# A change to a kernel

A Trainium2 kernel in raw Bass. Each change is traced through the code before it is run; then its result is given, and at the end why.

## The inputs

From the reference program:

~~~python
D_MODEL = 1024
BATCH = 1
SEQ = 256
DEPTH = 2
HEAD_DIM = 64
D_FF = 2816
MACARON_WEIGHT = 0.5
NORM_EPS = 1e-6
QBLK = 128
GATHER_QBLK = 16
NEG_INF = -1e30
FORCE_SCORE = 1e9
REL_BUCKETS = 32
REL_MAX_DIST = 1024
A_SLOT = 0
C_SLOT = 8
D_SLOT = 16
REL_SLOTS = 24
A_HEADS = 8
A_KV_HEADS = 2
A_WINDOW = 128
B_HEADS = 8
MLA_Q_RANK = 256
MLA_KV_RANK = 128
MLA_NOPE = 64
MLA_ROPE = 32
MLA_V = 64
ROPE_THETA = 10000.0
C_HEADS = 8
C_KV_HEADS = 2
CMP_BLOCK = 32
CMP_STRIDE = 16
CMP_HIDDEN = 256
SEL_BLOCK = 64
SEL_TOPK = 8
NSA_WINDOW = 256
D_HEADS = 8
MOBA_BLOCK = 256
MOBA_TOPK = 3
AB_COLS = (A_HEADS * HEAD_DIM, A_KV_HEADS * HEAD_DIM, A_KV_HEADS * HEAD_DIM, MLA_Q_RANK, MLA_KV_RANK, MLA_ROPE)
CD_COLS = (C_HEADS * HEAD_DIM,) + (C_KV_HEADS * HEAD_DIM,) * 6 + (3 * C_HEADS,) + (D_HEADS * HEAD_DIM,) * 3
AB_OUT = A_HEADS * HEAD_DIM + B_HEADS * MLA_V
CD_OUT = C_HEADS * HEAD_DIM + D_HEADS * HEAD_DIM
kernel_name = 'hybrid_swa_mla_nsa_moba_macaron'
def setup_inputs(seed: int = 0) -> dict:
    key = jax.random.key(seed)
    keys = iter(jax.random.split(key, 64))
    def normal(shape, scale):
        return scale * jax.random.normal(next(keys), shape, jnp.float32)
    def dense(fan_in, fan_out):
        return normal((fan_in, fan_out), fan_in ** -0.5)
    def gain(n):
        return 1.0 + normal((n,), 0.05)
    def add_ffn(d, prefix):
        d[prefix + '_pre'] = gain(D_MODEL)
        d[prefix + '_post'] = gain(D_MODEL)
        d[prefix + '_wg'] = dense(D_MODEL, D_FF)
        d[prefix + '_wu'] = dense(D_MODEL, D_FF)
        d[prefix + '_wd'] = dense(D_FF, D_MODEL)
    d = {}
    d['x'] = normal((BATCH, SEQ, D_MODEL), 1.0)
    d['rel_bias_table'] = normal((REL_BUCKETS, REL_SLOTS), 0.3)
    add_ffn(d, 'l0_ffn1')
    d['l0_mix_pre'] = gain(D_MODEL)
    d['l0_mix_post'] = gain(D_MODEL)
    d['l0_w_in'] = dense(D_MODEL, sum(AB_COLS))
    d['l0_sinks'] = normal((A_HEADS,), 0.5)
    d['l0_mla_q_norm'] = gain(MLA_Q_RANK)
    d['l0_mla_w_uq'] = dense(MLA_Q_RANK, B_HEADS * (MLA_NOPE + MLA_ROPE))
    d['l0_mla_kv_norm'] = gain(MLA_KV_RANK)
    d['l0_mla_w_ukv'] = dense(MLA_KV_RANK, B_HEADS * (MLA_NOPE + MLA_V))
    d['l0_w_out'] = dense(AB_OUT, D_MODEL)
    add_ffn(d, 'l0_ffn2')
    add_ffn(d, 'l1_ffn1')
    d['l1_mix_pre'] = gain(D_MODEL)
    d['l1_mix_post'] = gain(D_MODEL)
    d['l1_w_in'] = dense(D_MODEL, sum(CD_COLS))
    d['l1_nsa_pe_k'] = normal((CMP_BLOCK, HEAD_DIM), 0.3)
    d['l1_nsa_pe_v'] = normal((CMP_BLOCK, HEAD_DIM), 0.3)
    d['l1_nsa_wk1'] = dense(CMP_BLOCK * HEAD_DIM, CMP_HIDDEN)
    d['l1_nsa_wk2'] = dense(CMP_HIDDEN, HEAD_DIM)
    d['l1_nsa_wv1'] = dense(CMP_BLOCK * HEAD_DIM, CMP_HIDDEN)
    d['l1_nsa_wv2'] = dense(CMP_HIDDEN, HEAD_DIM)
    d['l1_w_out'] = dense(CD_OUT, D_MODEL)
    add_ffn(d, 'l1_ffn2')
    return d
def setup_inputs(seed=0):
    import zlib
    import numpy as np
    out = dict(_drawn_inputs(seed))
    spreads = {}
    factors = {'l0_sinks': 7.022,
     'l0_ffn2_post': 3.419,
     'l1_ffn1_post': 3.712,
     'l1_nsa_pe_k': 5.097,
     'l1_ffn2_pre': 2.966,
     'l1_ffn2_post': 4.397,
     'l1_mix_post': 3.24}
    for name, (base, spread) in spreads.items():
        noise = np.random.default_rng([zlib.crc32(name.encode()), seed]).standard_normal(out[name].shape)
        drawn = base * np.exp(spread * noise) if base else spread * noise
        out[name] = jnp.asarray(drawn.astype(out[name].dtype))
    for name, factor in factors.items():
        out[name] = (out[name] * factor).astype(out[name].dtype)
    return out
~~~

## The kernel

This version passes the check below. Parts that the changes do not touch are left out, as marked.

~~~python
import math
from contextlib import ExitStack
import numpy as np
import concourse.bass as bass
from concourse import mybir
F32 = mybir.dt.float32
F32R = mybir.dt.float32r
ALU = mybir.AluOpType
ACT = mybir.ActivationFunctionType
AX = mybir.AxisListType.X
P = 128
SEQ = 256
TILES = SEQ // P
D = 1024
KD = D // P
DFF = 2816
# ... lines 17 to 19 left out
HEADS = 8
BUCKETS, SLOTS, MAX_DIST = 32, 24, 1024
MLA_Q, MLA_KV, NOPE, ROPE = 256, 128, 64, 32
MLA_K = NOPE + ROPE
CMP_BLOCK, CMP_STRIDE, CMP_HID = 32, 16, 256
NCMP = (SEQ - CMP_BLOCK) // CMP_STRIDE + 1
CPAD = 16
CROW = 32
FB = 256
FBLOCKS = DFF // FB
FC = FB // P
PEEL = 3
MAIN = KD * 512
DOWN = FC * D
FFNS = ("l0_ffn1", "l0_ffn2", "l1_ffn1", "l1_ffn2")
STAGES = ("l0_ffn1", "l0_mix", "l0_ffn2", "l1_ffn1", "l1_mix", "l1_ffn2")
MIX0_BLOCKS = ((512, 512), (1024, 160), (0, 512))
MIX1_BLOCKS = ((512, 512), (0, 512), (1024, 280), "l1_nsa_wk1", "l1_nsa_wv1", (1304, 512), (1816, 512), (2328, 512))
# ... lines 38 to 47 left out
def trunk(nc, a, out):
# ... lines 49 to 55 left out
    total_blocks = n
# ... lines 57 to 70 left out
    TURNS = {name: i for i, name in enumerate(("norm0", "norm1", "out0", "norm2", "norm3", "norm4", "out1", "norm5"))}
    proj_base = {"w_in0": 0, "up": 2 * len(MIX0_BLOCKS), "w_in1": 2 * len(MIX0_BLOCKS) + 4}
    rstd_base, n = {}, 0
    for name, k in [("pre0", 2), ("post0", 2), ("pre1", 2), ("lat", 4), ("post1", 2), ("pre2", 2), ("post2", 2),
                    ("pre3", 2), ("post3", 2), ("pre4", 2), ("post4", 2), ("pre5", 2), ("post5", 2)]:
        rstd_base[name] = n
        n += k
    n_rstd = n
    ss_of, n = {}, 0
# ... lines 80 to 85 left out
    ATT = {"swa": 0, "mla": 1, "slc": 2, "win": 3, "moba": 4}
    UNITS = TILES * HEADS
    OUT_BEFORE = {"swa": 0, "mla": 2, "slc0": 4, "slc": 6, "win": 8, "moba": 10, "end": 12}
    LAG_T, LAG_V = 3, 5
    G_PRE, G_Q, G_KV, G_PEK, G_PEV, G_ROWS = 0, 48, 50, 51, 67, 83
    with ExitStack() as ctx:
        def sb(name, shape, dt=F32):
            return ctx.enter_context(nc.sbuf_tensor(name, shape, dt))
        def sem(name):
            return ctx.enter_context(nc.semaphore(name))
        ps = ctx.enter_context(nc.psum_tensor("ps", [P, 8, 512], F32))
# ... lines 97 to 99 left out
        raw_down = sb("raw_down", [P, DOWN])
        down_hi = sb("down_hi", [P, DOWN], F32R)
        down_lo = sb("down_lo", [P, DOWN], F32R)
        x = sb("x", [P, TILES, D])
        xn = sb("xn", [P, TILES, D])
        xt_hi = sb("xt_hi", [P, KD, SEQ], F32R)
        xt_lo = sb("xt_lo", [P, KD, SEQ], F32R)
        gpost = sb("gpost", [P, D])
        h = sb("h", [P, TILES, FB])
# ... lines 109 to 117 stand in the diff
        causal = sb("causal", [P, SEQ])
        cmp_off = sb("cmp_off", [P, TILES, CPAD])
        cmp_ok = sb("cmp_ok", [P, TILES, CPAD])
        grows = sb("grows", [G_ROWS, P])
        gcol = sb("gcol", [P, G_ROWS])
# ... lines 123 to 125 left out
        sumsq = sb("sumsq", [P, n_ss])
        meansq = sb("meansq", [P, n_rstd])
        rstd = sb("rstd", [P, n_rstd])
# ... lines 129 to 138 left out
        w2k = sb("w2k", [P, 2, 2, HEAD])
        w2v = sb("w2v", [P, 2, HEAD])
# ... lines 141 to 146 stand in the diff
        attn = raw_down[:, :].rearrange("p (t c) -> p t c", t=TILES)
        latent = val2[:, :, :, :].rearrange("p t a c -> p t (a c)")[:, :, 0:MLA_KV + ROPE]
# ... lines 149 to 174 left out
        x_landed = [sem("x_landed0"), sem("x_landed1")]
        first_landed = [sem("first_landed0"), sem("first_landed1")]
        small_landed, gains_landed = sem("small_landed"), sem("gains_landed")
        main_landed = [sem("main_landed0"), sem("main_landed1")]
        down_landed = sem("down_landed")
# ... lines 180 to 186 stand in the diff
        y_scaled, x_new = sem("y_scaled"), sem("x_new")
        xt_ready, xt_h, xt_done = sem("xt_ready"), sem("xt_h"), sem("xt_done")
        prep_ready, prep_done = sem("prep_ready"), sem("prep_done")
        t_ready, t_hi, t_done = sem("t_ready"), sem("t_hi"), sem("t_done")
        gu_ready, silu_done, h_ready = sem("gu_ready"), sem("silu_done"), sem("h_ready")
        ht_ready, ht_h, ht_l = sem("ht_ready"), sem("ht_h"), sem("ht_l")
        rows_step = sem("rows_step")
        proj_ready, proj_out = sem("proj_ready"), sem("proj_out")
# ... lines 195 to 216 left out
        def wait_block_used(eng, n, g=lambda c, k: c):
# ... lines 218 to 221 left out
            if s in FFNS:
                eng.wait_ge(gu_ready, g(2 * (FFNS.index(s) * FBLOCKS + m + 1), 2))
            elif s == "l0_mix":
# ... lines 225 to 239 stand in the diff
                return [lambda b: b[:, n % 2, 0:1536], lambda b: b[:, n % 2, 1536:2560]]
            width = 512
            if 0 <= m < len(MIX0_BLOCKS):
                width = MIX0_BLOCKS[m][1]
            m = n - first_block["l1_mix"]
            if 0 <= m < len(MIX1_BLOCKS) and not isinstance(MIX1_BLOCKS[m], str):
                width = MIX1_BLOCKS[m][1]
            def part(half_no):
                lo, hi = half_no * MAIN // 2, (half_no + 1) * MAIN // 2
# ... lines 249 to 251 left out
            return buf[:, 1024 * i:1024 * i + 480].rearrange("p (m g c) -> p m g c", m=16, g=2)
        def cmp_view(t):
# ... lines 254 to 263 stand in the diff
            return ps[:, 6 + job % 2, 0:SEQ]
        def t_bank_two(job):
            return ps[:, 6 + job % 2, :].rearrange("p (k t) -> p k t", k=2)
        @block.sync
        def _(sp):
            def ffn_main(w, j, n):
                cols = bass.ds(j * FB, FB) if not isinstance(j, int) else slice(j * FB, (j + 1) * FB)
                dst = raw[:, n % 2, :].rearrange("p (k two c) -> p k two c", two=2, c=FB)
# ... lines 272 to 365 left out
            def step(ins):
                steps[0] += 1
                ins.then_inc(const_step, 1)
                pool.wait_ge(const_step, steps[0])
# ... lines 370 to 462 left out
        def _(act):
# ... lines 464 to 467 left out
            def load_gpost(s):
                act.dma_start(gpost[:, :], bass.AP(tensor=a[f"{s}_post"].tensor, offset=0, ap=[[0, P], [1, D]]))\
                   .then_inc(gpost_landed, 16)
            def split_main(n, g=lambda c, k: c):
                if n > 0:
                    act.wait_ge(main_landed[n % 2], g(landed_value(n), 32))
                wait_block_used(act, n - 2, g)
                for i, part in enumerate(pieces(n)):
                    if n == 0:
                        act.wait_ge(first_landed[i], 32)
                    act.activation(part(w_hi), part(raw), ACT.Copy).then_inc(main_hi, 1)
            def turned_hi(name, t, gain=None):
                base = TURNS[name]
                for i, group in enumerate(XT_GROUPS):
# ... lines 482 to 508 stand in the diff
                    act.wait_ge(gu_ready, g(2 * (d0 + jc) + t + 1, 2))
                    if d0 + jc >= 1:
                        act.wait_ge(ht_ready, g(d0 + jc, 1))
                    r = rstd_base[f"pre{s_no}"] + t
                    if isinstance(jc, int) and jc == 0:
                        act.wait_ge(rstd_ready, r + 1)
# ... lines 515 to 526 stand in the diff
                        down_rows(jc, part, g)
                def step(jc, g, ahead):
                    if jc >= 1:
                        behind(jc - 1, g)
                    silu(jc, 0, g)
                    if ahead:
                        split_main(n0 + jc + 1, g)
                    silu(jc, 1, g)
                def fixed(c, k):
# ... lines 536 to 540 left out
                if later:
                    later()
# ... lines 543 to 554 stand in the diff
                    act.wait_ge(rstd_ready, r + 1)
                    act.wait_ge(proj_ready, j0 + t + 1)
                    for dst, src in copies(t):
                        act.activation(dst, src, ACT.Copy, scale=rstd[:, r:r + 1]).then_inc(proj_out, 1)
            def exps(*names):
                base = UNITS * ATT[names[0]]
                for u in range(base, base + UNITS * len(names)):
# ... lines 562 to 565 left out
                    act.activation(prob_slot(u)[:, 0:keys], prob_slot(u)[:, 0:keys], ACT.Exp,
                                   bias=low[:, u:u + 1], scale=-1.0, accum_out=total[:, u:u + 1]).then_inc(probs_ready, 1)
                    if u < UNITS and n % HEADS == HEADS - 1:
# ... lines 569 to 575 stand in the diff
            def load_first_bias():
# ... lines 577 to 585 stand in the diff
                                          (stage[:, t, 0:256], ps[:, 4 + t, 256:512])])
            split_main(n0 + 2)
# ... lines 588 to 614 left out
            for t in range(TILES):
                act.wait_ge(proj_ready, j0 + 2 + t + 1)
                scale = rstd[:, lat + 2 + t:lat + 3 + t]
                for b in range(2):
# ... lines 619 to 621 left out
                    act.activation(val[:, t, 256 * b:256 * b + 256].rearrange("p (h c) -> p h c", h=4),
                                   kv[:, :, NOPE:2 * NOPE], ACT.Copy, scale=scale).then_inc(proj_out, 1)
# ... lines 624 to 626 left out
            load_gpost("l0_mix")
# ... lines 628 to 643 stand in the diff
                                          (val2[:, t, 0, :], ps[:, 4 + t, 384:512])])
            split_main(n0 + 2)
            for i, z in enumerate((zk, zv)):
                act.wait_ge(t_done, job_base["kvc"] + i + 1)
                act.activation(z_part(down_hi, i), z, ACT.Copy).then_inc(z_hi, 1)
# ... lines 649 to 673 left out
            act.wait_ge(pv_ready, UNITS * len(ATT))
# ... lines 675 to 685 stand in the diff
                return pe.matmul(dst, lhs, rhs, start=start, stop=stop, skip_group_check=True)
            def three(dst, lhs_hi, lhs_lo, rhs_hi, rhs_lo, start, stop):
                mm(dst, lhs_hi, rhs_hi, start, False)
                mm(dst, lhs_hi, rhs_lo, False, False)
                return mm(dst, lhs_lo, rhs_hi, False, stop)
# ... lines 691 to 696 left out
            def turn_pairs(name, source, count):
                for k in range(count):
                    bank = t_bank(job_base[name] + k)
# ... lines 700 to 702 left out
                           for i in range(2) for t in range(TILES)])
# ... lines 704 to 714 stand in the diff
                    if s_no == 0:
# ... lines 716 to 729 stand in the diff
                    ins = three(ps[:, bank, 0:width], xt_hi[:, k, t * P:(t + 1) * P], xt_lo[:, k, t * P:(t + 1) * P],
                                main_view(w_hi, n, k, width), main_view(w_lo, n, k, width), k == 0, k == KD - 1)
# ... lines 732 to 748 stand in the diff
                        pe.wait_ge(ht_l, g(d0 + jc, 1))
                    for c in range(FC):
                        for t in range(TILES):
# ... lines 752 to 777 stand in the diff
                if aside:
                    aside()
# ... lines 780 to 785 left out
                with pe.Fori(0, (FBLOCKS - PEEL) // 2 - 1) as i:
                    for q in range(2):
# ... lines 788 to 790 left out
                        down(PEEL + q - 1, looped)
                        turn_h(PEEL + q, looped)
# ... lines 793 to 811 stand in the diff
                count = UNITS * len(parts)
# ... lines 813 to 838 left out
                for n in range(count + LAG_V):
                    if n < count:
                        scores(base + n)
                    if LAG_T <= n < count + LAG_T:
# ... lines 843 to 852 stand in the diff
            pe.transpose(ps[:, 3, 0:8], grows0, ident[0:8, 0:8]).then_inc(prep_ready, 1)
# ... lines 854 to 894 left out
            for i, src in enumerate((mla_q, mla_k)):
# ... lines 896 to 898 left out
                for hh in range(0, HEADS, 2):
                    if i == 0 and hh == 0:
                        pe.wait_ge(head_out, OUT_BEFORE["mla"])
                    turn_two(job_base["mla"] + (HEADS * i + hh) // 2, lambda t, k: src[:, t, hh + k, :], rows=MLA_K)
            pe.wait_ge(t_done, job_base["mla"] + 8)
# ... lines 904 to 912 stand in the diff
            j0 = proj_base["w_in1"]
# ... lines 914 to 988 left out
            attention(("slc", lambda hh: qk[:, hh, :], lambda hh: qk[:, 8, :],
                       lambda kt, hh: val2[:, kt, 0, HEAD * (hh // 4):HEAD * (hh // 4) + HEAD]),
                      ("win", lambda hh: qk[:, hh, :], lambda hh: qk[:, 9, :],
                       lambda kt, hh: val2[:, kt, 1, HEAD * (hh // 4):HEAD * (hh // 4) + HEAD]),
# ... lines 993 to 1001 stand in the diff
            outs = [0]
            shares = [0]
            def split_main(n, hi=None, which=(0, 1)):
                for i in which:
                    part = pieces(n)[i]
                    dve.wait_ge(main_hi, (2 * n + 1 if hi is None else hi) + i)
                    dve.tensor_tensor(part(w_lo), part(raw), part(w_hi).bitcast(F32), ALU.subtract).then_inc(main_lo, 1)
            def turned_lo(name, t, gain=None, chunks=range(KD)):
                for k in chunks:
                    group = next(group for group in XT_GROUPS if k in group)
                    if k == group[0]:
                        dve.wait_ge(xt_h, 16 * TURNS[name] + 8 * t + group[-1] + 1)
# ... lines 1014 to 1022 stand in the diff
                for k in range(count):
                    job = job_base[name] + k
                    dve.wait_ge(t_ready, job + 1)
                    dve.tensor_scalar(dst(k), t_bank(job), scale, None, ALU.mult).then_inc(t_done, 1)
# ... lines 1027 to 1035 left out
            def turned_by_group(name):
                heads = qk[:, 0:HEADS, :].rearrange("p (i k par) c -> p i par k c", i=2, par=2)
# ... lines 1038 to 1062 stand in the diff
                n0, d0 = first_block[STAGES[s_no]], u * FBLOCKS
                def mul(jc, t, g):
                    dve.wait_ge(silu_done, g(2 * (d0 + jc) + t + 1, 2))
                    r = rstd_base[f"pre{s_no}"] + t
                    dve.scalar_tensor_tensor(h[:, t, :], ps[:, 4 + t, FB:2 * FB], rstd[:, r:r + 1], h[:, t, :],
# ... lines 1068 to 1080 stand in the diff
                        down_rows(jc, part, g)
                def step(jc, g, ahead):
                    if jc >= 1:
                        behind(jc - 1, g)
                    mul(jc, 0, g)
                    if ahead:
                        split_main(n0 + jc + 1, hi=g(2 * (n0 + jc + 1) + 1, 2))
                    mul(jc, 1, g)
                def fixed(c, k):
                    return c
                step(0, fixed, True)
                if aside:
                    aside()
                step(1, fixed, True)
# ... lines 1095 to 1104 stand in the diff
                dve.wait_ge(share_step, shares[0])
            def attention(*parts):
# ... lines 1107 to 1141 left out
            def finish_plain(name, col, extra=None, gate_no=None, add=False):
                def finish(t):
# ... lines 1144 to 1157 left out
                    if add:
                        ins = dve.tensor_tensor(branch, head_bank(t), weights, ALU.mult)
# ... lines 1160 to 1167 left out
            def make_rows():
# ... lines 1169 to 1175 left out
                for b, first, last in BUCKET_RANGES:
                    width = last - first + 1
                    dve.tensor_copy(bias_rows[:, P - 1 + first:P + last],
                                    neg_table[:, b:b + 1].to_broadcast([SLOTS, width])).then_inc(rows_step, 1)
                dve.wait_ge(rows_step, N_ROWS - 1)
                dve.memset(bias_rows[0:HEADS, 2 * P - 1:ROW], BIG).then_inc(rows_step, 1)
                dve.tensor_scalar(neg_sinks[:, :], sinks[:, :], -1.0, None, ALU.mult).then_inc(neg_sinks_ready, 1)
            pre_norm(0, 0)
# ... lines 1184 to 1190 stand in the diff
            turned_plain("ka", 1, lambda k: qk[:, 8, :])
            for k in range(3):
                job = job_base["lat"] + k
                dve.wait_ge(t_hi, k + 1)
                dve.scalar_tensor_tensor(lat_lo[:, k, :], t_bank(job), gcol[:, G_Q + k:G_Q + k + 1],
                                         lat_hi[:, k, :].bitcast(F32), ALU.mult, ALU.subtract).then_inc(t_done, 1)
# ... lines 1197 to 1203 left out
            for i, (dst, scale) in enumerate(((mla_qt, -MLA_K ** -0.5), (mla_kt, 1.0))):
                if i == 0:
                    split_main(n0 + 4, which=(0,))
                for hh in range(0, HEADS, 2):
                    job = job_base["mla"] + (HEADS * i + hh) // 2
                    dve.wait_ge(t_ready, job + 1)
                    dve.tensor_scalar(dst[0:MLA_K, hh:hh + 2, :], t_bank_two(job)[0:MLA_K, :, :], scale, None, ALU.mult)\
# ... lines 1211 to 1226 stand in the diff
            for i, z in enumerate((zk, zv)):
                job = job_base["kvc"] + i
                dve.wait_ge(t_ready, job + 1)
                pe_cols = gcol[:, (G_PEK, G_PEV)[i]:(G_PEK, G_PEV)[i] + 16]
                for par in range(2):
                    for g in range(2):
                        rows = slice(64 * par, 64 * par + 64)
                        src = t_bank(job)[64 * g:64 * g + 64, :]
                        src = bass.AP(tensor=src.tensor, offset=src.offset + par,
                                      ap=[list(src.ap[0]), [2, 16], [CMP_STRIDE, NCMP]])
                        ins = dve.tensor_tensor(z[rows, :, g, :], src, spread(pe_cols[rows, :], [64, 16, NCMP]), ALU.add)
# ... lines 1238 to 1311 left out
            attention(("slc", lambda hh, keys: bias_of_slot(hh, keys), finish_plain("slc", 0, gate_no=1, add=True)),
                      ("win", lambda hh, keys: bias_of_slot(hh, keys), finish_plain("win", 0, gate_no=2, add=True)),
                      ("moba", lambda hh, keys: bias_of_slot(HEADS + hh, keys), finish_plain("moba", 512)))
# ... lines 1315 to 1324 stand in the diff
    return np.concatenate([np.cos(angle), np.sin(angle)], axis=1).astype(np.float32)
_INS = ["x", "rel_bias_table"]
# ... lines 1327 to 1346 left out
~~~

## The check

Each version is built for the chip and then run in the instruction-level simulator with its race detector on. The run must end, and the outputs must be finite and agree with the reference within bounds. A version can fail by a data race, a semaphore race, a deadlock, NaN or inf, wrong values, a read of memory that it has not written, or a refusal by the build. The simulator fills memory that was never written with NaN and refuses most reads of bytes that still belong to an earlier tile.

## Change 1, to the kernel above

~~~diff
--- before.py
+++ after.py
@@ -109,9 +109,10 @@
         ht_hi = sb("ht_hi", [P, FC, SEQ], F32R)
         ht_lo = sb("ht_lo", [P, FC, SEQ], F32R)
         bias = sb("bias", [P, 2 * HEADS, SEQ])
-        qk = sb("qk", [P, 10, SEQ])
-        val = sb("val", [P, TILES, 512])
-        val2 = sb("val2", [P, TILES, 2, P])
+        with nc.sbuf_tensor("end_hi", [P, DOWN], F32R) as end_hi, nc.sbuf_tensor("end_lo", [P, DOWN], F32R) as end_lo, \
+                nc.sbuf_tensor("end_ht", [P, 2, FC, SEQ], F32R) as end_ht:
+            pass
+        heads = sb("heads", [P, 2 * DOWN])
         logit = sb("logit", [P, 3, SEQ])
         probt = sb("probt", [P, 3, SEQ])
         ident = sb("ident", [P, P])
@@ -141,6 +142,10 @@
         hid = sb("hid", [P, 2, 2 * NCMP])
         ROW = SEQ + P
         rows_dram = nc.dram_tensor("bias_rows", [SLOTS, ROW], F32, kind="Internal").ap()
+        qk = heads[:, 0:10 * SEQ].rearrange("p (s c) -> p s c", s=10)
+        val = heads[:, 10 * SEQ:14 * SEQ].rearrange("p (t c) -> p t c", t=TILES)
+        val2 = heads[:, 14 * SEQ:16 * SEQ].rearrange("p (t a c) -> p t a c", t=TILES, a=2)
+        end_ht_hi, end_ht_lo = end_ht[:, 0, :, :], end_ht[:, 1, :, :]
         grows0 = probt[0:8, 0, 0:P]
         stage = xn
         bias_rows = logit[0:SLOTS, :, :].rearrange("p t c -> p (t c)")[:, 0:ROW]
@@ -180,7 +185,8 @@
         gpost_landed = sem("gpost_landed")
         rows_stored, bias_landed = sem("rows_stored"), sem("bias_landed")
         main_hi, main_lo = sem("main_hi"), sem("main_lo")
-        d_hi, d_lo, down_used = sem("d_hi"), sem("d_lo"), sem("down_used")
+        d_hi, d_lo = sem("d_hi"), sem("d_lo")
+        end_ready, end_h, end_l = sem("end_ready"), sem("end_h"), sem("end_l")
         const_step = sem("const_step")
         ss_ready, ms_ready, rstd_ready = sem("ss_ready"), sem("ms_ready"), sem("rstd_ready")
         y_ready = sem("y_ready")
@@ -225,15 +231,15 @@
                 if m <= len(MIX0_BLOCKS):
                     eng.wait_ge(proj_ready, 2 * (m + 1) + (2 if m == len(MIX0_BLOCKS) else 0))
                 else:
-                    eng.wait_ge(y_ready, 4 + 2 * (m - len(MIX0_BLOCKS)))
+                    eng.wait_ge(y_ready, 4 + 3 + (m - len(MIX0_BLOCKS) - 1))
             elif m >= len(MIX1_BLOCKS):
-                eng.wait_ge(y_ready, 16 + 2 * (m - len(MIX1_BLOCKS) + 1))
+                eng.wait_ge(y_ready, 16 + 3 + (m - len(MIX1_BLOCKS)))
             elif isinstance(MIX1_BLOCKS[m], str):
                 eng.wait_ge(hid_ready, m - 2)
             else:
                 eng.wait_ge(proj_ready, proj_base["w_in1"] + 2 * (m + 1 if m < 3 else m - 1))
         def y_value(s_no, t, part):
-            return 4 * s_no + (2 * t + part if STAGES[s_no] in FFNS else 2 * part + t) + 1
+            return 4 * s_no + 2 * t + part + 1
         def pieces(n):
             m = n - first_block["l0_mix"]
             if m == len(MIX0_BLOCKS):
@@ -254,10 +260,10 @@
             return hid_rows[:, t, :, :, 0:CPAD].rearrange("p g a c -> p (g a) c")
         def spread(ap, shape):
             return ap.unsqueeze(len(ap.shape)).to_broadcast(shape)
-        def xt_bank(t, k):
+        def xt_bank(name, t, k):
             i = next(i for i, group in enumerate(XT_GROUPS) if k in group)
             at = k - XT_GROUPS[i][0]
-            return ps[:, (4 if t == 0 else 0) + i, at * P:(at + 1) * P]
+            return ps[:, (4 if t == 0 or name.startswith("out") else 0) + i, at * P:(at + 1) * P]
         def down_part(buf, part):
             return buf[:, :].rearrange("p (c n) -> p c n", c=FC)[:, :, part * 512:part * 512 + 512]
         def t_bank(job):
@@ -482,27 +488,43 @@
                     act.wait_ge(xt_ready, 8 * base + 4 * t + i + 1)
                     for k in group:
                         kw = {} if gain is None else {"scale": gcol[:, gain + k:gain + k + 1]}
-                        act.activation(xt_hi[:, k, t * P:(t + 1) * P], xt_bank(t, k), ACT.Copy, **kw).then_inc(xt_h, 1)
-            def pre_norm(s_no):
-                if s_no == 0:
-                    act.wait_ge(prep_done, 1)
-                for t in range(TILES):
-                    turned_hi(f"norm{s_no}", t, gain=8 * s_no)
-                    if s_no == 0 and t == 0:
-                        split_main(0)
-                    r = ss_of[rstd_base[f"pre{s_no}"] + t]
-                    act.activation(xn[:, t, :], x[:, t, :], ACT.Square, accum_out=sumsq[:, r:r + 1]).then_inc(ss_ready, 1)
+                        act.activation(xt_hi[:, k, t * P:(t + 1) * P], xt_bank(name, t, k), ACT.Copy, **kw)\
+                           .then_inc(xt_h, 1)
+            def x_squares(s_no, t):
+                r = ss_of[rstd_base[f"pre{s_no}"] + t]
+                act.activation(xn[:, t, :], x[:, t, :], ACT.Square, accum_out=sumsq[:, r:r + 1]).then_inc(ss_ready, 1)
+            def first_norm():
+                act.wait_ge(prep_done, 1)
+                turned_hi("norm0", 0, gain=0)
+                split_main(0)
+                x_squares(0, 0)
+                turned_hi("norm0", 1, gain=0)
+                x_squares(0, 1)
+                load_gpost(STAGES[0])
+            def y_squares(s_no, t):
+                for part in range(2):
+                    act.wait_ge(y_ready, y_value(s_no, t, part))
+                    if t == 1:
+                        act.wait_ge(y_scaled, 4 * s_no + part + 1)
+                    r = ss_of[rstd_base[f"post{s_no}"] + t] + part
+                    act.activation(ps[:, ((4, 7), (0, 1))[t][part], :], ps[:, 2 * t + part, :], ACT.Square,
+                                   accum_out=sumsq[:, r:r + 1]).then_inc(ss_ready, 1)
+            def join(s_no, meanwhile):
+                y_squares(s_no, 0)
+                more = s_no + 1 < len(STAGES)
                 if STAGES[s_no] in FFNS:
-                    load_gpost(STAGES[s_no])
-            def post_squares(s_no):
-                for t in range(TILES):
-                    for part in range(2):
-                        act.wait_ge(y_ready, y_value(s_no, t, part))
-                        if t == 1:
-                            act.wait_ge(y_scaled, 4 * s_no + part + 1)
-                        r = ss_of[rstd_base[f"post{s_no}"] + t] + part
-                        act.activation(ps[:, (6, 0)[t] + part, :], ps[:, 2 * t + part, :], ACT.Square,
-                                       accum_out=sumsq[:, r:r + 1]).then_inc(ss_ready, 1)
+                    meanwhile()
+                if more:
+                    turned_hi(f"norm{s_no + 1}", 0, gain=8 * (s_no + 1))
+                if STAGES[s_no] not in FFNS:
+                    meanwhile()
+                y_squares(s_no, 1)
+                if more:
+                    x_squares(s_no + 1, 0)
+                    turned_hi(f"norm{s_no + 1}", 1, gain=8 * (s_no + 1))
+                    x_squares(s_no + 1, 1)
+                    if STAGES[s_no + 1] in FFNS:
+                        load_gpost(STAGES[s_no + 1])
             def ffn(u, s_no, aside=None, later=None):
                 n0, d0 = first_block[STAGES[s_no]], u * FBLOCKS
                 def silu(jc, t, g):
@@ -515,12 +537,17 @@
                     act.activation(h[:, t, :], ps[:, 4 + t, 0:FB], ACT.Silu, scale=rstd[:, r:r + 1]).then_inc(silu_done, 1)
                 def turned_h(jc, g):
                     act.wait_ge(ht_ready, g(d0 + jc + 1, 1))
-                    dst = xt_hi[:, 0:FC, :] if jc == FBLOCKS - 1 else ht_hi[:, :, :]
-                    act.activation(dst, ps[:, 6, :].rearrange("p (c t) -> p c t", c=FC), ACT.Copy).then_inc(ht_h, 1)
+                    act.activation(ht_hi[:, :, :], ps[:, 6, :].rearrange("p (c t) -> p c t", c=FC), ACT.Copy)\
+                       .then_inc(ht_h, 1)
+                def turned_end(t):
+                    act.wait_ge(*((end_ready, u + 1), (ht_ready, d0 + FBLOCKS))[t])
+                    src = ps[:, 6, :].rearrange("p (c t) -> p c t", c=FC)[:, :, t * P:(t + 1) * P]
+                    act.activation(end_ht_hi[:, :, t * P:(t + 1) * P], src, ACT.Copy).then_inc((end_h, ht_h)[t], 1)
                 def down_rows(jc, part, g):
                     if part == 0:
                         act.wait_ge(down_landed, g(16 * (d0 + jc + 1), 16))
-                    act.activation(down_part(down_hi, part), down_part(raw_down, part), ACT.Copy).then_inc(d_hi, 1)
+                    dst = end_hi if isinstance(jc, int) and jc == FBLOCKS - 1 else down_hi
+                    act.activation(down_part(dst, part), down_part(raw_down, part), ACT.Copy).then_inc(d_hi, 1)
                 def behind(jc, g):
                     turned_h(jc, g)
                     for part in range(2):
@@ -543,12 +570,15 @@
                 with act.Fori(0, (FBLOCKS - PEEL) // 2) as i:
                     for q in range(2):
                         step(2 + q, lambda c, k, i=i: c + (2 * k if k != 32 else 32) * i, True)
-                step(FBLOCKS - 1, fixed, n0 + FBLOCKS < total_blocks)
-                act.wait_ge(down_used, 2 * (d0 - u + FBLOCKS - 2) + 1)
-                down_rows(FBLOCKS - 1, 0, fixed)
-                turned_h(FBLOCKS - 1, fixed)
-                act.wait_ge(down_used, 2 * (d0 - u + FBLOCKS - 1))
-                down_rows(FBLOCKS - 1, 1, fixed)
+                behind(FBLOCKS - 2, fixed)
+                silu(FBLOCKS - 1, 0, fixed)
+                if n0 + FBLOCKS < total_blocks:
+                    split_main(n0 + FBLOCKS)
+                turned_end(0)
+                for part in range(2):
+                    down_rows(FBLOCKS - 1, part, fixed)
+                silu(FBLOCKS - 1, 1, fixed)
+                join(s_no, lambda: turned_end(1))
             def project_out(j0, s_no, copies):
                 for t in range(TILES):
                     r = rstd_base[f"pre{s_no}"] + t
@@ -569,7 +599,7 @@
                         act.wait_ge(sink_added, t + 1)
                         cols = slice(HEADS * t, HEADS * (t + 1))
                         act.activation(sink_exp[:, cols], sink_exp[:, cols], ACT.Exp).then_inc(sink_done, 1)
-            pre_norm(0)
+            first_norm()
             def store_rows():
                 act.wait_ge(rows_step, N_ROWS)
                 act.dma_start(rows_dram[:, :], bias_rows).then_inc(rows_stored, 16)
@@ -577,9 +607,7 @@
                 act.wait_ge(rows_stored, 16)
                 load_bias(0, HEADS)
             ffn(0, 0, store_rows, load_first_bias)
-            post_squares(0)
             n0 = first_block["l0_mix"]
-            pre_norm(1)
             j0 = proj_base["w_in0"]
             split_main(n0 + 1)
             project_out(j0, 1, lambda t: [(stage[:, t, 768:1024], ps[:, 4 + t, 0:256]),
@@ -628,16 +656,10 @@
             load_bias(HEADS, 2 * HEADS)
             for t in range(TILES):
                 turned_hi("out0", t)
-            split_main(n0 + 6)
-            post_squares(1)
-            pre_norm(2)
+            join(1, lambda: split_main(n0 + 6))
             ffn(1, 2)
-            post_squares(2)
-            pre_norm(3)
             ffn(2, 3)
-            post_squares(3)
             n0 = first_block["l1_mix"]
-            pre_norm(4)
             j0 = proj_base["w_in1"]
             split_main(n0 + 1)
             project_out(j0, 4, lambda t: [(stage[:, t, 512:896], ps[:, 4 + t, 0:384]),
@@ -675,11 +697,8 @@
             load_gpost("l1_mix")
             for t in range(TILES):
                 turned_hi("out1", t)
-            split_main(n0 + 10)
-            post_squares(4)
-            pre_norm(5)
+            join(4, lambda: split_main(n0 + 10))
             ffn(3, 5)
-            post_squares(5)
         @block.tensor
         def _(pe):
             def mm(dst, lhs, rhs, start, stop):
@@ -704,11 +723,11 @@
             def turn_four(name, at):
                 for i in range(2):
                     turn_two(job_base[name] + i, lambda t, k: stage[:, t, at + (2 * i + k) * P:at + (2 * i + k + 1) * P])
-            def turn_whole(src, t, before=lambda k: None):
+            def turn_whole(src, t, name, before=lambda k: None):
                 for group in XT_GROUPS:
                     before(group[-1])
                     for k in group:
-                        ins = pe.transpose(xt_bank(t, k), src[:, t, k * P:(k + 1) * P], ident[:, :])
+                        ins = pe.transpose(xt_bank(name, t, k), src[:, t, k * P:(k + 1) * P], ident[:, :])
                     ins.then_inc(xt_ready, 1)
             def turn_x(s_no, t):
                 def x_is_new(k):
@@ -716,14 +735,13 @@
                         pe.wait_ge(x_landed[t], 16)
                     else:
                         pe.wait_ge(x_new, 4 * (s_no - 1) + 2 * t + k // (KD // 2) + 1)
-                turn_whole(x, t, x_is_new)
-            def product(n, t, width, bank, lo=None, chunks=None, midway=None):
+                turn_whole(x, t, f"norm{s_no}", x_is_new)
+            def product(n, t, width, bank, lo=None, chunks=None, midway={}):
                 for k in range(KD):
-                    if k == KD // 2 and midway:
-                        midway()
+                    if k in midway:
+                        midway[k]()
                     if chunks is not None:
-                        need = max(8 * t + k + 1, (9, 16)[t] if chunks.startswith("out") else 0)
-                        pe.wait_ge(xt_done, 16 * TURNS[chunks] + need)
+                        pe.wait_ge(xt_done, 16 * TURNS[chunks] + 8 * t + k + 1)
                     if k % (KD // 2) == 0:
                         half_no = k // (KD // 2)
                         pe.wait_ge(main_lo, (2 * n + 1 if lo is None else lo) + half_no)
@@ -732,17 +750,19 @@
                 return ins
             def ffn(u, s_no, aside=None):
                 n0, d0 = first_block[STAGES[s_no]], u * FBLOCKS
-                turn_x(s_no, 0)
-                def gate_up(jc, g, between=None):
+                if s_no == 0:
+                    turn_x(s_no, 0)
+                def gate_up(jc, g, between=None, tiles=range(TILES)):
                     n = n0 + jc
                     first = isinstance(jc, int) and jc == 0
-                    for t in range(TILES):
+                    for t in tiles:
                         if t == 1 and between:
                             between()
                         if d0 + jc >= 1:
                             pe.wait_ge(h_ready, g(2 * (d0 + jc - 1) + t + 1, 2))
                         product(n, t, 512, 4 + t, lo=g(2 * n + 1, 2), chunks=f"norm{s_no}" if first else None,
-                                midway=(lambda: turn_x(s_no, 1)) if first and t == 0 else None).then_inc(gu_ready, 1)
+                                midway={KD // 2 if s_no == 0 else KD - 1: lambda: turn_x(s_no, 1)}
+                                if first and t == 0 else {}).then_inc(gu_ready, 1)
                 def turn_h(jc, g):
                     pe.wait_ge(h_ready, g(2 * (d0 + jc) + 2, 2))
                     if d0 + jc >= 1:
@@ -752,26 +772,33 @@
                             at = c * SEQ + t * P
                             ins = pe.transpose(ps[:, 6, at:at + P], h[:, t, c * P:(c + 1) * P], ident[:, :])
                     ins.then_inc(ht_ready, 1)
-                def down(jc, g, parts=(0, 1)):
-                    last = jc == FBLOCKS - 1
-                    if parts[0] == 0:
-                        pe.wait_ge(ht_l, g(d0 + jc + 1, 1))
-                    hi, lo = (xt_hi, xt_lo) if last else (ht_hi, ht_lo)
-                    order = [(t, part) for t in range(TILES) for part in range(2)]
-                    if not last:
-                        order = [(t, part) for part in parts for t in range(TILES)]
-                    for i, (t, part) in enumerate(order):
-                        if t == 0:
-                            pe.wait_ge(d_lo, g(2 * (d0 + jc) + part + 1, 2))
-                        for c in range(FC):
-                            cols = slice(c * D + part * 512, c * D + part * 512 + 512)
-                            ins = three(ps[:, 2 * t + part, :], hi[:, c, t * P:(t + 1) * P],
-                                        lo[:, c, t * P:(t + 1) * P], down_hi[:, cols], down_lo[:, cols],
-                                        jc == 0 and c == 0, last and c == FC - 1)
-                        if last:
-                            ins.then_inc(y_ready, 1)
-                        elif i % 2 == 1:
-                            ins.then_inc(down_used, 1)
+                def turn_end(t):
+                    pe.wait_ge(h_ready, 2 * (d0 + FBLOCKS - 1) + t + 1)
+                    if t == 0:
+                        pe.wait_ge(ht_l, d0 + FBLOCKS - 1)
+                    for c in range(FC):
+                        at = c * SEQ + t * P
+                        ins = pe.transpose(ps[:, 6, at:at + P], h[:, t, c * P:(c + 1) * P], ident[:, :])
+                    ins.then_inc((end_ready, ht_ready)[t], 1)
+                def rows_product(jc, t, part, operands):
+                    hi, lo, w_down_hi, w_down_lo = operands
+                    for c in range(FC):
+                        cols = slice(c * D + part * 512, c * D + part * 512 + 512)
+                        ins = three(ps[:, 2 * t + part, :], hi[:, c, t * P:(t + 1) * P], lo[:, c, t * P:(t + 1) * P],
+                                    w_down_hi[:, cols], w_down_lo[:, cols], jc == 0 and c == 0,
+                                    jc == FBLOCKS - 1 and c == FC - 1)
+                    return ins
+                usual, at_end = (ht_hi, ht_lo, down_hi, down_lo), (end_ht_hi, end_ht_lo, end_hi, end_lo)
+                def down(jc, g, tiles=range(TILES)):
+                    pe.wait_ge(ht_l, g(d0 + jc + 1, 1))
+                    for part in range(2):
+                        pe.wait_ge(d_lo, g(2 * (d0 + jc) + part + 1, 2))
+                        for t in tiles:
+                            rows_product(jc, t, part, usual)
+                def down_end(t, part):
+                    pe.wait_ge(*((end_l, u + 1), (ht_l, d0 + FBLOCKS))[t])
+                    pe.wait_ge(d_lo, 2 * (d0 + FBLOCKS - 1) + part + 1)
+                    rows_product(FBLOCKS - 1, t, part, at_end).then_inc(y_ready, 1)
                 def fixed(c, k):
                     return c
                 gate_up(0, fixed)
@@ -793,19 +820,24 @@
                 gate_up(FBLOCKS - 2, fixed)
                 down(FBLOCKS - 3, fixed)
                 turn_h(FBLOCKS - 2, fixed)
-                gate_up(FBLOCKS - 1, fixed)
-                down(FBLOCKS - 2, fixed, parts=(0,))
-                turn_h(FBLOCKS - 1, fixed)
-                down(FBLOCKS - 2, fixed, parts=(1,))
-                down(FBLOCKS - 1, fixed)
+                gate_up(FBLOCKS - 1, fixed, tiles=(0,))
+                down(FBLOCKS - 2, fixed, tiles=(0,))
+                turn_end(0)
+                gate_up(FBLOCKS - 1, fixed, tiles=(1,))
+                down_end(0, 0)
+                down_end(0, 1)
+                turn_end(1)
+                down(FBLOCKS - 2, fixed, tiles=(1,))
+                down_end(1, 0)
+                if s_no + 1 < len(STAGES):
+                    turn_x(s_no + 1, 0)
+                down_end(1, 1)
             def project(n, job, width, bank, s_no=None, between=None):
-                if s_no is not None:
-                    turn_x(s_no, 0)
                 for t in range(TILES):
                     if t == 1 and between:
                         between()
                     ins = product(n, t, width, bank + t, chunks=None if s_no is None else f"norm{s_no}",
-                                  midway=(lambda: turn_x(s_no, 1)) if s_no is not None and t == 0 else None)
+                                  midway={KD - 1: lambda: turn_x(s_no, 1)} if s_no is not None and t == 0 else {})
                     ins.then_inc(proj_ready, 1)
             def attention(*parts):
                 base = UNITS * ATT[parts[0][0]]
@@ -843,10 +875,15 @@
                         turn_probs(base + n - LAG_T)
                     if n >= LAG_V:
                         values(base + n - LAG_V)
-            def w_out(turned, n):
-                for part in range(2):
-                    for t in range(TILES):
-                        ins = product(n + part, t, 512, 2 * t + part, chunks=turned if part == 0 else None)
+            def w_out(turned, n, s_no):
+                turn_whole(attn, 0, turned)
+                def turn_other():
+                    pe.wait_ge(xt_done, 16 * TURNS[turned] + KD)
+                    turn_whole(attn, 1, turned)
+                aside = {(0, 0): {KD // 2: turn_other}, (1, 0): {KD - 2: lambda: turn_x(s_no + 1, 0)}}
+                for t in range(TILES):
+                    for part in range(2):
+                        ins = product(n + part, t, 512, 2 * t + part, chunks=turned, midway=aside.get((t, part), {}))
                         ins.then_inc(y_ready, 1)
             pe.wait_ge(const_step, 2)
             pe.wait_ge(gains_landed, 16)
@@ -904,9 +941,7 @@
             attention(("mla", lambda hh: mla_qt[0:MLA_K, hh, :], lambda hh: mla_kt[0:MLA_K, hh, :],
                        lambda kt, hh: val[:, kt, hh * HEAD:(hh + 1) * HEAD]))
             pe.wait_ge(head_out, OUT_BEFORE["slc0"])
-            for t in range(TILES):
-                turn_whole(attn, t)
-            w_out("out0", n0 + 4)
+            w_out("out0", n0 + 4, 1)
             ffn(1, 2)
             ffn(2, 3)
             n0 = first_block["l1_mix"]
@@ -993,9 +1028,7 @@
                       ("moba", lambda hh: moba_q[:, 4 * (hh % 2) + hh // 2, :], lambda hh: moba_k[:, hh // 2, :],
                        lambda kt, hh: val[:, kt, hh * HEAD:(hh + 1) * HEAD]))
             pe.wait_ge(head_out, OUT_BEFORE["end"])
-            for t in range(TILES):
-                turn_whole(attn, t)
-            w_out("out1", n0 + 8)
+            w_out("out1", n0 + 8, 4)
             ffn(3, 5)
         @block.vector
         def _(dve):
@@ -1014,9 +1047,9 @@
                     hi = xt_hi[:, k, t * P:(t + 1) * P].bitcast(F32)
                     lo = xt_lo[:, k, t * P:(t + 1) * P]
                     if gain is None:
-                        ins = dve.tensor_tensor(lo, xt_bank(t, k), hi, ALU.subtract)
+                        ins = dve.tensor_tensor(lo, xt_bank(name, t, k), hi, ALU.subtract)
                     else:
-                        ins = dve.scalar_tensor_tensor(lo, xt_bank(t, k), gcol[:, gain + k:gain + k + 1], hi,
+                        ins = dve.scalar_tensor_tensor(lo, xt_bank(name, t, k), gcol[:, gain + k:gain + k + 1], hi,
                                                        ALU.mult, ALU.subtract)
                     ins.then_inc(xt_done, 1)
             def turned_plain(name, count, dst, scale=1.0):
@@ -1038,25 +1071,36 @@
                 turned_q(name, lambda i, par: i, lambda i, par: heads[:, i, par, :, :])
             def pre_norm(s_no, t):
                 turned_lo(f"norm{s_no}", t, gain=8 * s_no)
-            def post_norm(s_no):
+            def y_scale(s_no, t):
                 weight = (0.5 if STAGES[s_no] in FFNS else 1.0) * D ** 0.5
                 r = rstd_base[f"post{s_no}"]
+                if t == 0:
+                    dve.wait_ge(gpost_landed, 16 * (s_no + 1))
+                for part in range(2):
+                    cols = slice(part * 512, part * 512 + 512)
+                    dve.wait_ge(ss_ready, ss_of[r + t] + part + 1)
+                    dve.scalar_tensor_tensor(xn[:, t, cols], ps[:, 2 * t + part, :], weight, gpost[:, cols],
+                                             ALU.mult, ALU.mult).then_inc(y_scaled, 1)
+            def x_update(s_no, t):
+                r = rstd_base[f"post{s_no}"]
+                dve.wait_ge(rstd_ready, r + t + 1)
+                for part in range(2):
+                    cols = slice(part * 512, part * 512 + 512)
+                    dve.wait_ge(y_scaled, 4 * s_no + 2 * t + part + 1)
+                    dve.scalar_tensor_tensor(x[:, t, cols], xn[:, t, cols], rstd[:, r + t:r + t + 1], x[:, t, cols],
+                                             ALU.mult, ALU.add).then_inc(x_new, 1)
+            def join(s_no, meanwhile):
                 more = s_no + 1 < len(STAGES)
-                dve.wait_ge(gpost_landed, 16 * (s_no + 1))
-                for t in range(TILES):
-                    for part in range(2):
-                        cols = slice(part * 512, part * 512 + 512)
-                        dve.wait_ge(ss_ready, ss_of[r + t] + part + 1)
-                        dve.scalar_tensor_tensor(xn[:, t, cols], ps[:, 2 * t + part, :], weight, gpost[:, cols],
-                                                 ALU.mult, ALU.mult).then_inc(y_scaled, 1)
-                    if t == 1 and more:
-                        pre_norm(s_no + 1, 0)
-                    dve.wait_ge(rstd_ready, r + t + 1)
-                    for part in range(2):
-                        cols = slice(part * 512, part * 512 + 512)
-                        dve.wait_ge(y_scaled, 4 * s_no + 2 * t + part + 1)
-                        dve.scalar_tensor_tensor(x[:, t, cols], xn[:, t, cols], rstd[:, r + t:r + t + 1], x[:, t, cols],
-                                                 ALU.mult, ALU.add).then_inc(x_new, 1)
+                y_scale(s_no, 0)
+                if STAGES[s_no] in FFNS:
+                    meanwhile()
+                x_update(s_no, 0)
+                if more:
+                    pre_norm(s_no + 1, 0)
+                if STAGES[s_no] not in FFNS:
+                    meanwhile()
+                y_scale(s_no, 1)
+                x_update(s_no, 1)
                 if more:
                     pre_norm(s_no + 1, 1)
             def ffn(u, s_no, aside=None):
@@ -1068,13 +1112,20 @@
                                              ALU.mult, ALU.mult).then_inc(h_ready, 1)
                 def turned_h(jc, g):
                     dve.wait_ge(ht_h, g(d0 + jc + 1, 1))
-                    hi, lo = (xt_hi[:, 0:FC, :], xt_lo[:, 0:FC, :]) if jc == FBLOCKS - 1 else (ht_hi[:, :, :], ht_lo[:, :, :])
-                    dve.tensor_tensor(lo, ps[:, 6, :].rearrange("p (c t) -> p c t", c=FC), hi.bitcast(F32), ALU.subtract)\
-                       .then_inc(ht_l, 1)
+                    dve.tensor_tensor(ht_lo[:, :, :], ps[:, 6, :].rearrange("p (c t) -> p c t", c=FC),
+                                      ht_hi[:, :, :].bitcast(F32), ALU.subtract).then_inc(ht_l, 1)
+                def turned_end(t):
+                    dve.wait_ge(*((end_h, u + 1), (ht_h, d0 + FBLOCKS))[t])
+                    cols = slice(t * P, (t + 1) * P)
+                    src = ps[:, 6, :].rearrange("p (c t) -> p c t", c=FC)[:, :, cols]
+                    dve.tensor_tensor(end_ht_lo[:, :, cols], src, end_ht_hi[:, :, cols].bitcast(F32), ALU.subtract)\
+                       .then_inc((end_l, ht_l)[t], 1)
                 def down_rows(jc, part, g):
                     dve.wait_ge(d_hi, g(2 * (d0 + jc) + part + 1, 2))
-                    dve.tensor_tensor(down_part(down_lo, part), down_part(raw_down, part),
-                                      down_part(down_hi, part).bitcast(F32), ALU.subtract).then_inc(d_lo, 1)
+                    at_end = isinstance(jc, int) and jc == FBLOCKS - 1
+                    hi, lo = (end_hi, end_lo) if at_end else (down_hi, down_lo)
+                    dve.tensor_tensor(down_part(lo, part), down_part(raw_down, part), down_part(hi, part).bitcast(F32),
+                                      ALU.subtract).then_inc(d_lo, 1)
                 def behind(jc, g):
                     turned_h(jc, g)
                     for part in range(2):
@@ -1095,10 +1146,15 @@
                 with dve.Fori(0, (FBLOCKS - PEEL) // 2) as i:
                     for q in range(2):
                         step(2 + q, lambda c, k, i=i: c + 2 * k * i, True)
-                step(FBLOCKS - 1, fixed, n0 + FBLOCKS < total_blocks)
-                down_rows(FBLOCKS - 1, 0, fixed)
-                turned_h(FBLOCKS - 1, fixed)
-                down_rows(FBLOCKS - 1, 1, fixed)
+                behind(FBLOCKS - 2, fixed)
+                mul(FBLOCKS - 1, 0, fixed)
+                if n0 + FBLOCKS < total_blocks:
+                    split_main(n0 + FBLOCKS)
+                turned_end(0)
+                for part in range(2):
+                    down_rows(FBLOCKS - 1, part, fixed)
+                mul(FBLOCKS - 1, 1, fixed)
+                join(s_no, lambda: turned_end(1))
             def link(ins):
                 shares[0] += 1
                 ins.then_inc(share_step, 1)
@@ -1184,7 +1240,6 @@
             split_main(0)
             pre_norm(0, 1)
             ffn(0, 0, make_rows)
-            post_norm(0)
             n0 = first_block["l0_mix"]
             split_main(n0 + 1)
             split_main(n0 + 2)
@@ -1211,16 +1266,12 @@
                        .then_inc(t_done, 1)
             attention(("mla", lambda hh, keys: causal[:, SEQ - keys:SEQ], finish_plain("mla", 512)))
             turned_lo("out0", 0)
-            turned_lo("out0", 1, chunks=range(1))
             split_main(n0 + 4, which=(1,))
-            turned_lo("out0", 1, chunks=range(1, KD))
+            turned_lo("out0", 1)
             split_main(n0 + 5)
-            split_main(n0 + 6)
-            post_norm(1)
+            join(1, lambda: split_main(n0 + 6))
             ffn(1, 2)
-            post_norm(2)
             ffn(2, 3)
-            post_norm(3)
             n0 = first_block["l1_mix"]
             split_main(n0 + 1)
             split_main(n0 + 2)
@@ -1315,10 +1366,8 @@
             for t in range(TILES):
                 turned_lo("out1", t)
             split_main(n0 + 9)
-            split_main(n0 + 10)
-            post_norm(4)
+            join(4, lambda: split_main(n0 + 10))
             ffn(3, 5)
-            post_norm(5)
 def rope_tables():
     inv = (np.float32(10000.0) ** (-np.arange(0, ROPE, 2, dtype=np.float32) / np.float32(ROPE))).astype(np.float32)
     angle = np.arange(SEQ, dtype=np.float32)[:, None] * inv[None, :]
~~~

### Trace

1. Hunks in order.
- Allocation: `end_hi`, `end_lo`, `end_ht` are opened and closed, then `heads` follows. `qk`, `val`, `val2` become views of `heads`.
- Semaphores: `down_used` goes; `end_ready`, `end_h`, `end_l` come.
- `wait_block_used` and `y_value`: new `y_ready` numbers, tile-major everywhere.
- `xt_bank`: for the `out*` turns, tile 1 moves from banks 0-3 to banks 4-7.
- ACT: `join`, `y_squares` with scratch banks (4, 7) and (0, 1), `x_squares`, `turned_end`, and the last down rows into `end_hi`.
- PE: `midway` is a dict, `need` loses its `(9, 16)` term, and `turn_end`, `down_end`, tile-major `w_out` and an early `turn_x(s_no+1, 0)` come in.
- DVE: `y_scale`, `x_update`, `join`, `turned_end`; the chunk-0 `turned_lo("out0", 1, ...)` ahead of the second half split is gone.

2. Space and overlay. `DOWN` = 2 x 1024 = 2048, so `end_hi` and `end_lo` take 8192 B each and `end_ht` takes 2 x 2 x 256 x 4 = 4096 B. `heads` is 16384 B; qk 10240 + val 4096 + val2 2048 = 16384 as before, so growth is zero. If released space is reused in order, `end_ht` covers `logit` (3072 B) and the first 1024 B of `probt`. Are `bias_rows` (in `logit`) and `grows0` (in `probt`) still live when `end_ht` is first written? `grows0` is transposed at the start. `load_first_bias` waits `rows_stored` 16 on ACT, inside ffn 0, and `later()` is called before the last block's `turned_end(0)`. Both are dead by then.

3. Overlay with attention data. The first write of `end_hi` in ffn 1 comes after ACT's `join(1)`, which waits on `y_ready` values that follow PE's last reads of qk and val. In the other direction, DVE's `y_scale` waits `ss_ready`, fed by squares that waited for all four `y_ready` of the ffn, so PE has finished with `end_*` before mix data returns. Closed on the printed lines.

4. `y_ready` numbers. `y_value` = 4s + 2t + part + 1. For mix 0, block n0+4 serves (0,0) and (1,0), counts 5 and 7; the new wait for m = 4 gives 4+3+0 = 7, and m = 5 gives 8. For mix 1, m = 8 gives 19 = 16 + 3, and m = 9 gives 20. These agree.

5. FFN end, block 10. PE runs gate_up tile 0 into bank 4, down(9) tile 0, `turn_end(0)` into bank 6, gate_up tile 1 into bank 5, down_end (0,0), (0,1), `turn_end(1)`, down(9) tile 1, down_end(1,0), `turn_x`, down_end(1,1). Does `turn_end(1)` write bank 6 while tile 0 is being read? `down_end(0, ...)` already waited `end_l` u+1, which DVE raises on its read after `end_h`; both readers are done. Does tile-0 Square into bank 4 meet `mul(10, 0)`? PE's `turn_end(0)` waited `h_ready` 2(d0+10)+1 before `y_ready`. Closed.

6. FFN deadlock check. ACT: behind(9), silu(10,0), split, `turned_end(0)`, rows, silu(10,1), y_squares(0), `turned_end(1)`, then turned_hi for the next norm. DVE mirrors this: `y_scale(0)`, `turned_end(1)`, `x_update(0)`, pre_norm. PE's `turn_x(s+1, 0)` needs `x_new` 4s+1 and 4s+2, which need tile 0's squares and `ht_h`, both issued earlier. PE's `turn_end(1)` needs only `h_ready`. No cycle.

7. `turn_x(s+1, 0)` writes banks 4-7. Bank 4 and 7 Square scratch is finished through `ss_ready`, `rstd_ready`, `x_new`. Bank 6's lo read precedes `x_update(0)` on DVE, and PE's own `ht_l` wait in down_end(1,0) covers it. Bank 5 is covered by `h_ready`. For tile 1, `turn_x` writes banks 0-3 after `x_new` of tile 1, whose `rstd_ready` follows the Squares. The order of `sumsq` columns is unchanged: post t0, t1, then pre t0, t1. The lines computing rstd are left out.

8. Mix stage, `w_out("out0", n0+4, 1)`. `turn_whole(attn, 0)` fills banks 4-7. Product (0,0) into bank 0 runs k = 0..3; at k = 4 `turn_other` waits `xt_done` 16T+8 and transposes attn tile 1, again into banks 4-7, group 0 in bank 4. Product (0,0) then runs k = 4..7 and raises `y_ready` to 5. Its waits are `xt_done` 16T + 8·0 + k + 1, at most 16T+8, and `main_lo` for both halves of n0+4.

9. Question: who reads bank 4 after `turn_other`, and who writes it next? Readers: ACT `turned_hi("out0", 1)` and DVE `turned_lo("out0", 1)`, whose chunk 0 is `tensor_tensor(lo, xt_bank(name, t, k), hi, ...)`. Next writer: ACT in `join(1)`, `y_squares(1, 0)` part 0, `act.activation(ps[:, 4, :], ps[:, 0, :], ACT.Square)`, after `y_ready` >= 5 only, since the `y_scaled` wait is for `t == 1`. ACT's own reads come before it.

10. Does anything order DVE's tile-1 read before that write? DVE's order is turned_lo(out0, 0), split n0+4 half 1, turned_lo(out0, 1), split n0+5. `y_ready` 5 needs `main_lo` 2(n0+4)+2, raised before the tile-1 reads, and `xt_done` 16T+8, raised by tile 0. Neither needs `xt_done` 16T+9. The old `need` demanded at least 9 for tile 0, and the old DVE order placed chunk 0 ahead of the half-1 split; both went. ACT waits on no DVE semaphore between `turned_hi("out0", 1)` and the Square. The read and the write of bank 4 are unordered.

11. Part 1's Square goes to bank 7 after `y_ready` 6. Product (0,1) needs `main_lo` of n0+5, which DVE issues after all of turned_lo(out0, 1). The dependency covers bank 7 in mix 0, and leaves bank 4 alone exposed. In mix 1 both tiles' `turned_lo("out1", t)` stand before `split_main(n0 + 9)`, and (0,0) again waits only for 16T+8: the same gap.

12. By the Trainium skill's PSUM page, ScalarE and VectorE on one bank and quadrant at once is a collision, and a ScalarE write there needs a semaphore guard against VectorE's read. Timing may separate them: PE still has twelve 512-column matmuls after `turn_other`, while DVE's chunk 0 comes early. That is timing, with no wait behind it.

13. Rest of the mix join. The (1,0) midway at k = 6 runs `turn_x(2, 0)` into banks 4-7 after `x_new` of tile 0, which follows turned_lo(out0, 1) on DVE; fine. `split_main(n0+6)` on ACT waits `y_ready` 7, reached after turn_x, whose needs are already issued. No deadlock. Tile-0 `xt_hi` columns are overwritten only after product (0,1); fine.

14. Weighing. Numbers, overlay and deadlock checks close. One fault stands: ACT's Square scratch in bank 4 against DVE's `turned_lo("out0", 1)` chunk 0, first met in mix 0 and again in mix 1. The missing order holds on every schedule, though actual overlap is only possible. A race detector working from semaphore order should report it. The forecast is a data race on PSUM bank 4.

Verdict before the run: it fails with a data race (chance of passing: 27 in 100).

### Result

The version failed with a data race.

~~~text
PsumBankConflict: PSUM bank conflict (core 0): Activation WRITE(ps) and the earlier DVE READ(ps) both use PSUM bank 4, partitions 0-31, and nothing orders them: the earlier instruction is DVE instruction #294 and engine Activation is only synchronized with DVE instructions through #293.
Prior Instruction I-6703 : DVE TensorTensor wait:S[xt_h]>=41 out=[dt.float32r@xt_lo_set+128:[[2048, 128], [1, 128]]] in=[dt.float32@ps_set+2048:[[4096, 128], [1, 128]], dt.float32@xt_hi_set+128:[[2048, 128], [1, 128]]] op=AluOpType.subtract  update:S[xt_done]++1
Current Instruction I-926 : ACT Activation wait:S[y_ready]>=5 out=[dt.float32@ps_set+2048:[[4096, 128], [1, 512]], dt.float32@sumsq_set+12:[[40, 128], [1, 1]]] in=[dt.float32@ps_set:[[4096, 128], [1, 512]], 0, 1, 0] func=ActivationFunctionType.Square  update:S[ss_ready]++1
~~~

## Trying a fix

Steps 9 and 10 found this, and step 11 its twin in mix 1. Prior I-6703, DVE #294, is `turned_lo("out0", 1)` chunk 0, `xt_h` >= 41 = 32 + 8 + 1; current I-926 is the part-0 Square into bank 4 behind `y_ready` >= 5. Product (0, 0) must wait for that chunk.

~~~diff
--- before.py
+++ after.py
@@ -881,5 +881,8 @@
                     pe.wait_ge(xt_done, 16 * TURNS[turned] + KD)
                     turn_whole(attn, 1, turned)
-                aside = {(0, 0): {KD // 2: turn_other}, (1, 0): {KD - 2: lambda: turn_x(s_no + 1, 0)}}
+                def first_bank_read():
+                    pe.wait_ge(xt_done, 16 * TURNS[turned] + KD + 1)
+                aside = {(0, 0): {KD // 2: turn_other, KD - 1: first_bank_read},
+                         (1, 0): {KD - 2: lambda: turn_x(s_no + 1, 0)}}
                 for t in range(TILES):
                     for part in range(2):
~~~

The wait at k = 7 makes `y_ready` 5, and 17 in mix 1, follow DVE's tile-1 chunk 0, so the Square into bank 4 is ordered. The transposes come at k = 4, and DVE's half-1 split needs only `main_hi`, so no cycle appears. Bank 7 is held by the next block's `main_lo`. The left-out load of `raw_down`, where `attn` lives, may hide a second fault, since tile 1 is now transposed later. Chance of passing: 79 in 100.

The patched version passed the check.

The pass confirms that the printed race is gone and that no other fault was hidden in this run; the patched version was not run on a chip. The patch cures the fault: it adds one wait, for a single chunk, and keeps the new banks and order. It gives up only the overlap of product (0, 0)'s last chunk with that read. Its mix 1 half was not tested alone. The doubt over `raw_down` rested on left-out lines.

## Why change 1 failed

The deciding rule is that two engines on one bank × quadrant must be ordered; it is in the message and in the Trainium skill's PSUM page. Before the change, tile 1 lay in banks 0-3, tile 0's Squares went to banks 6 and 7, and the `(9, 16)` term held PE. On a chip, a meeting would be a collision error with wrong read data; an early Square would also spoil `xt_lo`.

The trace in hindsight. The forecast was right, with the right pair, bank and stage. Step 10 decided it.

Step 3 is false in one phrase: `y_scale` is fed by squares "that waited for all four `y_ready`". `y_scale(s_no, 0)` follows waits for 4s+1 and 4s+2 only; the tile-1 call comes after 4s+3 and 4s+4. The closing holds through that later call.

Step 11's "the same gap" in mix 1 follows from the printed lines. DVE's `split_main(n0 + 8)` itself is left out, but `main_lo` counts the blocks in order, and nothing stands between the two `turned_lo("out1", t)` and `split_main(n0 + 9)`. So the split of n0+8 comes before both tiles' reads and does not hold PE for them. The failing run stopped in mix 0, and the patched version waits in mix 1 as well, so no run tested it. The passing run meets no failure from the overlay, numbering and deadlock doubts of steps 2 to 7 and 13.

To carry over. When a change moves transposed tiles or scratch output to other PSUM banks, or loosens a semaphore threshold, list, for each bank and quadrant, the last access by every engine, and check that the next access by another engine is ordered after it. This holds even if both only read, or if a write only stores discarded values.
